# A change to a kernel

A Trainium2 kernel in raw Bass. Each change is traced through the code before it is run; then its result is given, and at the end why.

## The inputs

From the reference program:

~~~python
D_MODEL = 1024
BATCH = 1
SEQ = 512
DEPTH = 2
HEAD_DIM = 64
D_MIX = D_MODEL
RWKV_HEADS = (3 * D_MIX) // (8 * HEAD_DIM)
D_RWKV = RWKV_HEADS * HEAD_DIM
ATTN_HEADS = (3 * D_MIX) // (8 * HEAD_DIM)
D_ATTN = ATTN_HEADS * HEAD_DIM
D_CONV = D_MIX - D_RWKV - D_ATTN
DECAY_LORA = 32
ICLR_LORA = 32
GATE_LORA = 64
CONV_WIDTH = 31
DILATED_PATTERNS = ((128, 1), (512, 4), (2048, 16))
ATTN_BLOCK = 128
D_FF = 2816
NORM_EPS = 1e-6
RWKV_GN_EPS = 64e-5
CONV_LN_EPS = 1e-5
D_SHIFT = 3 * D_RWKV + DECAY_LORA + ICLR_LORA + GATE_LORA
D_IN = D_SHIFT + 3 * D_ATTN + 2 * D_CONV
N_A = DEPTH // 2
N_B = DEPTH - N_A
MEM_LEN = 256
MEM_HEADS = 4
MEM_DH = D_MODEL // (2 * MEM_HEADS)
MEM_WIDTH = MEM_HEADS * MEM_DH
GLA_HEADS = 4
GLA_DV = D_MODEL // (2 * GLA_HEADS)
GLA_DK = GLA_DV // 2
GLA_QK = GLA_HEADS * GLA_DK
GLA_V = GLA_HEADS * GLA_DV
GLA_RANK = 16
GLA_TAU = 16.0
GLA_CHUNK = 64
NSA_HEADS = 8
NSA_GROUPS = 2
NSA_HPG = NSA_HEADS // NSA_GROUPS
CMP_BLOCK = 32
EPS = 1e-6
def setup_inputs(seed=0):
    out = dict(first_inputs(seed))
    for name, value in second_inputs(seed + 1).items():
        if name != "x":
            out[name + "_2"] = value
    return out
def setup_inputs(seed=0):
    import zlib
    import numpy as np
    out = dict(_drawn_inputs(seed))
    spreads = {}
    factors = {'rwkv_w2': 3.643,
     'rwkv_ln_b': 5.383,
     'attn_q_norm': 4.761,
     'attn_k_norm': 4.672,
     'conv_dw_b': 2.773,
     'conv_ln_b': 5.671,
     'g_mix_2': 4.487,
     'g_ffn_2': 3.788,
     'g_mem_2': 8.0,
     'conv_b_2': 8.0,
     'a_b_alpha_2': 8.0,
     'a_g_head_2': 8.0,
     'g_kv_2': 8.0,
     'pe_k_2': 8.0,
     'pe_v_2': 34.752,
     'g_final_2': 7.939}
    for name, (base, spread) in spreads.items():
        noise = np.random.default_rng([zlib.crc32(name.encode()), seed]).standard_normal(out[name].shape)
        drawn = base * np.exp(spread * noise) if base else spread * noise
        out[name] = __import__('jax').numpy.asarray(drawn.astype(out[name].dtype))
    for name, factor in factors.items():
        out[name] = (out[name] * factor).astype(out[name].dtype)
    return out
~~~

## The kernel

This version passes the check below. Parts that the changes do not touch are left out, as marked.

~~~python
import math
from contextlib import ExitStack, contextmanager
from dataclasses import dataclass
from typing import Any
import numpy as np
import concourse.bass as bass
from concourse import mybir
F32 = mybir.dt.float32
F32R = mybir.dt.float32r
ALU = mybir.AluOpType
ACT = mybir.ActivationFunctionType
AX = mybir.AxisListType
P = 128
D = 1024
T = 512
NT = T // P
KD = D // P
FF = 2816
KF = FF // P
# ... lines 20 to 25 left out
CV = 2
TAPS = 31
# ... lines 28 to 31 left out
NORMED_FIRST = 12
# ... lines 33 to 36 left out
HALF = T // 2
QUARTER = KD // 2 * P
SHIFTED = 10
NGC = T // GC
NCMP = 31
NEG = -1e30
def columns(widths):
    at, out = 0, {}
# ... lines 45 to 85 left out
class Phases:
# ... lines 87 to 90 left out
    def phase(self, *names):
        nc = self.nc
        own = self.FIRST + self.SIZE * (self.n % 2)
# ... lines 94 to 96 left out
        with ExitStack() as ctx:
            sems = [ctx.enter_context(nc.semaphore(f"{n}_{self.n}", num=own + i)) for i, n in enumerate(names)]
            block = ctx.enter_context(nc.Block())
# ... lines 100 to 102 left out
            yield (block, *sems)
@dataclass
class Product:
# ... lines 106 to 127 left out
    def place(self, i):
        return i if self.order is None else self.order[i]
    def paired_next(self):
        return self.kind == "residual" and self.next_gain is not None and self.next.kind == "gated"
# ... lines 132 to 138 stand in the diff
    def makes_beside(self, i):
        if self.kind != "projected" or self.next is None or self.next.gain is None:
# ... lines 141 to 152 stand in the diff
    return out
def residual(weights, source, factor, next_gain):
    return Product("residual", weights, KD, source, factor=factor, next_gain=next_gain)
def projected(weights, m, source, dst, n=T, gain=None, same_norm=False, beside=(), order=None, heads=False, decays=False, arranges=False):
    return Product("projected", weights, m, source, n=n, dst=dst, gain=gain, same_norm=same_norm, beside=beside, order=order, heads=heads, decays=decays, arranges=arranges)
class Core:
    SLOTS = 3
    SLOT = 4 * QUARTER
# ... lines 161 to 167 left out
    AT_TEMPS = AT_SMALL + SMALL
    N_TEMPS = max(align(NCB), 8 * T + 8)
    AT_WORK = AT_TEMPS + N_TEMPS
# ... lines 171 to 178 stand in the diff
    AT_BIG = AT_WORK + 53 * T
    AT_MIX = AT_BIG + align(M_IN * (T + 1))
    def __init__(self, nc, ctx, dram):
        self.nc, self.dram, self.phases, self.chains = nc, dram, Phases(nc), 0
        base = -(-nc.sbuf_base // 32) * 32
        at = lambda name, shape, offset, dt=F32: nc.alloc_sbuf_tensor_at(name, shape, dt, offset=base + 4 * offset)
# ... lines 185 to 192 left out
        self.masks = at("masks", [P, NCB], self.AT_TEMPS)
        self.tile_raw = at("raw_tiles", [P, self.SLOTS, self.SLOT], self.AT_WORK)
        self.tile_lo = at("tile_lo", [P, self.SLOTS, self.SLOT], self.AT_WORK, F32R)
# ... lines 196 to 204 stand in the diff
        self.hid_lo = at("hid_lo", [P, KF // 2, T], self.AT_HID + KF // 2 * T, F32R)
        self.turn_raw = at("turn_raw", [P, KD // 2, 4 * HALF], self.AT_TURN + 4 * (KD // 2) * HALF)
        self.open_squared = at("open_squared", [P, KD, T], self.AT_HID)
        self.fresh = at("fresh", [P, KD, T], self.AT_SUM_HI)
# ... lines 209 to 219 left out
        (self.par2_landed, self.consts_landed, self.par1_landed, self.half_landed, self.half_hi, self.half_split,
         self.cleared) = (ctx.enter_context(nc.semaphore(name, num=222 + KD + k)) for k, name in enumerate(opening))
        self.slot_sems = [[ctx.enter_context(nc.semaphore(f"raw_slot{r}_{s}", num=100 + 4 * s + r)) for r in range(4)] for s in range(2)]
# ... lines 223 to 245 left out
        at = j + first
# ... lines 247 to 251 left out
    def chain(self, products, source, gain=None, at_start=(), prefetched=0):
        nc, banks, R = self.nc, self.banks, self.SLOTS
        landed = self.slot_sems[self.chains % 2]
# ... lines 255 to 258 left out
        if source == "x":
            turns, fed, summed_sets = KD // 2, KD, 1
        for k, p in enumerate(products):
# ... lines 262 to 283 left out
            if p.kind == "gated":
                pairs += p.m
                tapped += 3 * p.m + 1 if p.taps is not None else 0
            beside += len(p.beside)
            p.beside_landed = 16 * beside
            frees += len(p.blocked) if p.kind == "gated" else p.m
        units = [(p, i) for p in products for i in range(p.m)]
        last = len(units) - 1
        is_pair = lambda u: 0 <= u <= last and units[u][0].kind == "gated"
# ... lines 293 to 299 stand in the diff
            if p.kind == "gated":
                self.multiplied_before.append(multiplied_so_far)
                multiplied_so_far += 6 if in_blocks(u) else 1
            frees += in_blocks(u) or not is_pair(u)
            self.frees.append(frees)
        bank_read = lambda u: (own["prod_ready"], units[u][0].pairs + units[u][1] + 1) if is_pair(u) and not in_blocks(u) else (bank_free, self.frees[u])
        names = ("unit_done", "multiplied", "hi_ready", "tile_split", "bank_free", "added_up", "sum_hi_ready", "sum_split", "kept", "read_out", "up_made",
# ... lines 307 to 310 left out
        with self.phases.phase(*names) as (block, *sems):
# ... lines 312 to 316 left out
            nth = lambda u: self.nth_blocked[units[u][0].pairs + units[u][1]]
            @block.sync
            def _(sp):
# ... lines 320 to 323 left out
                for u, (p, i) in enumerate(units):
                    name, at, kc = p.weights
                    if u >= prefetched:
                        if u >= R:
                            sp.wait_ge(unit_done, u - R + 1)
                        n = self.SLOT if p.kind == "gated" else kc * P
                        sp.dma_start(self.tile_raw[:, u % R, 0:n], self.weight_part(name, at, p.stride * i)).then_inc(landed[u % R], 16)
# ... lines 331 to 350 left out
            def _(pe):
# ... lines 352 to 364 left out
                def tile(u, p, i):
                    hi, lo = self.sources(p.source)
                    ready = own["hid_ready"] if p.source == "hid" else src_ready
                    bank = banks[u % 2][:, 0:p.n]
# ... lines 369 to 377 left out
                    mm.then_inc(unit_done, 1)
                    if i == 0 and p.normed:
                        sum_of_squares(p)
                def straight_pair(u, p, i):
                    up_bank, gate_bank = self.whole_banks(u)
                    one = lambda at, block, j: at[:, block * QUARTER + j * P:block * QUARTER + (j + 1) * P]
                    opens = source == "x" and u == 0
                    if opens:
                        pe.wait_ge(self.half_split, 1)
                    for bank, blocks in ((gate_bank, (0, 1)), (up_bank, (3, 2))):
                        if not (opens and blocks[0] == 0):
                            pe.wait_ge(tile_split, u + 1)
                        for c in range(KD):
# ... lines 391 to 395 left out
                            nc.tensor.matmul(bank, wh, self.src_lo[:, c, :], start=False, stop=False)
                            mm = nc.tensor.matmul(bank, wl, self.src_hi[:, c, :], start=False, stop=(c == KD - 1))
                        mm.then_inc(multiplied if blocks[0] == 0 else unit_done, 1)
                        if blocks[0] == 0 and p.normed and i == (1 if u < 2 and source == "x" else 0):
                            sum_of_squares(p)
                def pair(u, p, i):
                    s, before = self.nth_blocked[p.pairs + i], self.multiplied_before[p.pairs + i]
                    half = lambda at, k: at[:, k * HALF:(k + 1) * HALF]
# ... lines 404 to 410 stand in the diff
                        for j in range(KD // 2):
                            (wh, wl), (hi, lo) = weights(block, j), by(j)
                            nc.tensor.matmul(bank, wh, hi, start=start and j == 0, stop=False, skip_group_check=True)
                            nc.tensor.matmul(bank, wh, lo, start=False, stop=False, skip_group_check=True)
                            mm = nc.tensor.matmul(bank, wl, hi, start=False, stop=(j == KD // 2 - 1), skip_group_check=True)
# ... lines 416 to 434 stand in the diff
                        pe.wait_ge(*bank_read(u - 2))
                    if p.in_blocks(i):
                        pair(u, p, i)
# ... lines 438 to 446 left out
            @block.scalar
            def _(act):
                def split_hi(u):
                    act.wait_ge(landed[u % R], 16 * (u // R + 1))
# ... lines 451 to 461 stand in the diff
                    act.wait_ge(self.consts_landed, 16)
                    nc.scalar.activation(rstd, banks[7][:, 0:p.n], ACT.Ln, bias=self.c("eps6"), scale=1.0 / D).then_inc(logged, 1)
                    act.wait_ge(logged, p.rstds)
                    nc.scalar.activation(rstd, rstd, ACT.Exp, scale=-0.5).then_inc(rstd_ready, 1)
                if source == "x":
                    self.open_activations(act, own, landed[0])
                else:
                    for k in range(KD):
                        nc.scalar.activation(self.hid_hi[:, k, :], self.mix[:, k, :], ACT.Copy).then_inc(src_hi_ready, 1)
                        if k == 0:
                            split_hi(0)
                for u, (p, i) in enumerate(units):
                    if u < last and not (source == "x" and u == 1):
                        split_hi(u + 1)
                    if p.in_blocks(i):
# ... lines 477 to 489 stand in the diff
                    if source == "x" and u < 4:
                        self.turns_hi(act, own, p, i)
                    if source == "x" and u == 0:
                        split_hi(2)
                    if i == 0 and p.normed:
# ... lines 495 to 508 left out
            @block.vector
            def _(dve):
                v = nc.vector
                def split_lo(u):
                    dve.wait_ge(hi_ready, u + 1)
                    if in_blocks(u):
# ... lines 515 to 526 stand in the diff
                    for k in range(KD):
                        dve.wait_ge(src_hi_ready, k + 1)
                        v.tensor_tensor(self.hid_lo[:, k, :], self.mix[:, k, :], self.hid_hi[:, k, :].bitcast(F32), ALU.subtract).then_inc(src_ready, 1)
                        if k == 0:
                            split_lo(0)
# ... lines 532 to 540 stand in the diff
                    if is_pair(u - 1):
# ... lines 542 to 561 stand in the diff
                        dve.wait_ge(unit_done, u + 1)
                        v.tensor_tensor(p.dst[:, p.place(i), 0:p.n], banks[u % 2][:, 0:p.n], self.rstd_of(p), ALU.mult).then_inc(bank_free, 1)
                    made = p.makes_beside(i)
                    for c in made:
# ... lines 566 to 605 left out
    def norm_heads(self, dve, own, p, i):
        n = i - 4 - NORMED_FIRST
        if 0 <= n < self.HEAD_CHUNKS and n % 2:
            for m in (n - 1, n):
                one = self.pj(p.place(NORMED_FIRST + m))
# ... lines 611 to 614 left out
    def shift_tokens(self, pool, own, p):
        g, shifted = self.nc.gpsimd, own["shifted"]
        step = self.units("ring", 4, 1)[:, 0, :]
        pool.wait_ge(own["bank_free"], p.tiles + 1)
        g.memset(self.proj[:, :, 0:1], 0.0).then_inc(shifted, 1)
        for n in range(SHIFTED):
# ... lines 621 to 623 left out
            g.tensor_tensor(step, self.proj[:, c, 0:T], self.pj(c), ALU.subtract).then_inc(shifted, 1)
# ... lines 625 to 630 left out
    def prepared_memory(self, cc):
        one = lambda mem, i: self.units(mem, i, 1)[:, 0, :]
# ... lines 633 to 694 left out
    def prepare_vectors(self, dve, own, p, i):
        v, prepared = self.nc.vector, own["prepared"]
        ends = self.small[:, 0:RW * NCH].rearrange("p (c n) -> p c n", c=RW)
        for cc, first in enumerate(PREPARED_AT):
# ... lines 699 to 728 left out
            if i == first + 5:
# ... lines 730 to 734 left out
                v.scalar_tensor_tensor(val, sums[1][:, :], -1.0 / HD, val, ALU.mult, ALU.add).then_inc(prepared, 1)
# ... lines 736 to 753 left out
    def make_fresh(self, dve, own, p, c):
        one, fresh = self.make_source(p)
# ... lines 756 to 759 left out
        self.nc.vector.tensor_scalar(fresh[:, c % 2, :], one[:, c, :], p.gain[:, c:c + 1], None, ALU.mult).then_inc(own["made_fresh"], 1)
    def make_hi(self, act, own, p, c):
        one, fresh = self.make_source(p)
        hi, _ = self.sources(p.source)
        act.wait_ge(own["made_fresh"], p.made + c + 1)
        self.nc.scalar.activation(hi[:, c, :], fresh[:, c % 2, :], ACT.Copy).then_inc(own["made_hi"], 1)
# ... lines 766 to 769 left out
    def make_lo(self, dve, own, p, c):
        v = self.nc.vector
        one, fresh = self.make_source(p)
        hi, lo = self.sources(p.source)
        dve.wait_ge(own["made_hi"], p.made + c + 1)
        v.tensor_tensor(lo[:, c, :], fresh[:, c % 2, :], hi[:, c, :].bitcast(F32), ALU.subtract).then_inc(own["src_ready"], 1)
        if p.source == "mem":
            total = self.mem_temps[:, 3, :]
            dve.wait_ge(own["made_squared"], c + 1)
            if c == 0:
                v.tensor_copy(total, self.mem_temps[:, 2, :]).then_inc(own["made_sum"], 1)
            else:
                dve.wait_ge(own["made_sum"], c)
                v.tensor_tensor(total, total, self.mem_temps[:, 2, :], ALU.add).then_inc(own["made_sum"], 1)
    def pair_banks(self, u):
        first, carried, single = (self.banks[n] for n in ((1, 4, 5) if u % 2 else (0, 2, 3)))
        return first[:, 0:HALF], carried[:, 0:HALF], (single[:, 0:HALF], single[:, HALF:T])
# ... lines 787 to 812 stand in the diff
        prod = self.temps[:, 4 + n % 2, :]
        return prod[:, 0:HALF], prod[:, HALF:T]
    def keep_carried(self, act, own, u, p, i):
        n = p.pairs + i
        s, before = self.nth_blocked[n], self.multiplied_before[n]
        if n >= 2:
            act.wait_ge(own["hid_ready"], n - 1)
        act.wait_ge(own["multiplied"], before + 1)
        self.nc.scalar.activation(self.kept_halves(n)[1], self.pair_banks(u)[1], ACT.Copy).then_inc(own["kept"], 1)
    def keep_first(self, act, own, u, p, i):
# ... lines 823 to 835 stand in the diff
        tile = self.weight_part(name, at, 0)
        chunk = lambda k: sp.dma_start(self.x[:, k, :], dram["x"][:, k, :]).then_inc(self.x_landed[k], 16)
        sp.dma_start(self.par2[:, :], dram["par2"]).then_inc(self.par2_landed, 16)
        sp.dma_start(self.tile_raw[:, 0, 0:half], tile[:, 0:half]).then_inc(self.half_landed, 16)
        for k in range(4):
            chunk(k)
        sp.dma_start(self.tile_raw[:, 0, half:2 * half], tile[:, half:2 * half]).then_inc(landed, 16)
# ... lines 843 to 849 left out
    def open_sum(self, dve, own):
        v = self.nc.vector
        dve.wait_ge(own["x_squared"], 2)
        v.tensor_tensor(self.squares, self.open_squared[:, 0, :], self.open_squared[:, 1, :], ALU.add).then_inc(own["sum_done"], 1)
        for k in range(2, KD):
            dve.wait_ge(own["x_squared"], k + 1)
            dve.wait_ge(own["sum_done"], k - 1)
            v.tensor_tensor(self.squares, self.squares, self.open_squared[:, k, :], ALU.add).then_inc(own["sum_done"], 1)
        dve.wait_ge(self.consts_landed, 16)
        dve.wait_ge(self.par1_landed, 16)
    def open_activations(self, act, own, landed):
        nc, half = self.nc, self.SLOT // 2
# ... lines 862 to 864 left out
        nc.scalar.activation(self.tile_hi[:, 0, 0:half], self.tile_raw[:, 0, 0:half], ACT.Copy).then_inc(self.half_hi, 1)
        for k in range(KD):
            act.wait_ge(own["next_ready"], k + 1)
            nc.scalar.activation(self.src_hi[:, k, :], self.fresh[:, k, :], ACT.Copy).then_inc(own["next_hi"], 1)
            if k == 4:
                act.wait_ge(landed, 16)
                nc.scalar.activation(self.tile_hi[:, 0, half:2 * half], self.tile_raw[:, 0, half:2 * half], ACT.Copy).then_inc(own["hi_ready"], 1)
            if k >= KD // 2:
                self.open_square(act, own, k - KD // 2)
    def open_source(self, dve, own, gain):
        v, half = self.nc.vector, self.SLOT // 2
# ... lines 876 to 878 left out
        for k in range(KD + 1):
# ... lines 880 to 882 left out
            if k:
                dve.wait_ge(own["next_hi"], k)
                v.tensor_tensor(self.src_lo[:, k - 1, :], self.fresh[:, k - 1, :], self.src_hi[:, k - 1, :].bitcast(F32), ALU.subtract).then_inc(own["src_ready"], 1)
            if k == 0:
                dve.wait_ge(self.half_hi, 1)
                split(slice(0, half)).then_inc(self.half_split, 1)
            if k == 5:
                dve.wait_ge(own["hi_ready"], 1)
                split(slice(half, 2 * half)).then_inc(own["tile_split"], 1)
    def turns_hi(self, act, own, p, i):
        for j in p.turned_at(i):
            act.wait_ge(own["turned"], p.turns + j + 1)
            self.nc.scalar.activation(self.turn_hi[:, j, :], self.turn_raw[:, j, :], ACT.Copy).then_inc(own["turn_hi_ready"], 1)
    def make_turns(self, dve, own, p, i):
        v, step = self.nc.vector, own["turn_step"]
        half = lambda at, k: at[:, k * HALF:(k + 1) * HALF]
        dve.wait_ge(own["next_ready"], p.fresh + KD)
        for j in p.turned_at(i):
            early, late, raw, n = self.fresh[:, j, :], self.fresh[:, KD // 2 + j, :], self.turn_raw[:, j, :], p.turns + j
# ... lines 902 to 906 left out
            v.tensor_tensor(half(raw, 2), half(late, 0), half(raw, 0), ALU.subtract).then_inc(own["turned"], 1)
# ... lines 908 to 922 left out
    def add_residual(self, dve, own, p, i, u, between):
        v, bank, levelled = self.nc.vector, self.banks[u % 2], self.temps[:, 6, :]
        one, squared = self.x[:, i, :], self.temps[:, 3, :]
        dve.wait_ge(own["unit_done"], u + 1)
        if p.by_rstd:
            if p.added + i:
                dve.wait_ge(own["x_added"], p.added + i)
            v.tensor_tensor(levelled, bank[:, :], self.temps[:, 2, :], ALU.mult).then_inc(own["bank_free"], 1)
            dve.wait_ge(own["bank_free"], self.frees[u])
            v.scalar_tensor_tensor(one, levelled, float(p.factor), one, ALU.mult, ALU.add).then_inc(own["x_added"], 1)
        else:
            v.scalar_tensor_tensor(one, bank[:, :], float(p.factor), one, ALU.mult, ALU.add).then_inc(own["bank_free"], 1)
        if p.next_gain is not None:
            dve.wait_ge(*self.x_ready(own, p, i, u))
            fresh = self.fresh_of(p, i)
            v.tensor_scalar(fresh, one, p.next_gain[:, i:i + 1], None, ALU.mult).then_inc(own["next_ready"], 1)
            dve.wait_ge(own["next_hi"], p.fed + i + 1)
            v.tensor_tensor(self.src_lo[:, i, :], fresh, self.src_hi[:, i, :].bitcast(F32), ALU.subtract).then_inc(own["src_ready"], 1)
        between()
        if p.squared:
            dve.wait_ge(own["x_squared"], p.squares_before + i + 1)
            if i == 0:
                v.tensor_copy(self.squares, squared).then_inc(own["sum_done"], 1)
            else:
                dve.wait_ge(own["sum_done"], p.sums + i)
                v.tensor_tensor(self.squares, self.squares, squared, ALU.add).then_inc(own["sum_done"], 1)
    def open_gate(self, act, own, p, i):
        n = p.pairs + i
        one = self.temps[:, n % 2, :]
# ... lines 952 to 961 left out
        self.nc.vector.tensor_tensor(self.temps[:, n % 2, 0:HALF], self.pair_banks(u)[2][0], self.kept_halves(n)[0], ALU.add).then_inc(own["read_out"], 1)
# ... lines 963 to 967 left out
        self.nc.vector.tensor_tensor(gate[:, HALF:T], self.pair_banks(u)[0], self.kept_halves(n)[0], ALU.add).then_inc(own["read_out"], 1)
# ... lines 969 to 973 left out
    def level_gate(self, dve, own, p, i, source):
        v, n, at, rstd = self.nc.vector, p.pairs + i, p.offset + i, self.rstd_of(p)
        gate, raw, taps_done = self.temps[:, n % 2, :], self.gate_room[:, n % 2, :], own["taps_done"]
# ... lines 977 to 1021 left out
    def attention_pairs(self, pairs, scale, values=(), finish=False, ahead=None):
        nc, banks = self.nc, self.banks
        units = [(c, i, b) for c, pair in enumerate(pairs) for i in reversed(range(NT)) for b in range(len(pair["sets"]))]
        n, nb = len(units), len(pairs[0]["sets"])
        SE = self.units("arena", 22, 8).rearrange("p (s e) t -> p s e t", e=2)
# ... lines 1027 to 1038 left out
        with self.phases.phase(*names) as (block, *sems):
# ... lines 1040 to 1104 left out
            def _(act):
# ... lines 1106 to 1110 left out
                for s in range(n + 3):
                    if s < n:
                        for e in range(2):
                            act.wait_ge(biased, 2 * s + e + 1)
                            one = SE[:, s % 4, e, 0:keys[s]]
# ... lines 1116 to 1130 left out
            def _(pool):
                for u in range(n):
                    c, i, b = units[u]
                    pool.wait_ge(inverted, (2 if pairs[c].get("gates") is not None else 1) * (u + 1))
                    one = SE[:, u % 4, 0, 0:keys[u]]
                    nc.gpsimd.tensor_scalar(one, one, rec[:, 2 * u:2 * u + 1], None, ALU.mult).then_inc(normed_p, 1)
            @block.vector
            def _(dve):
# ... lines 1139 to 1145 left out
                def invert(u):
# ... lines 1147 to 1155 left out
                    one = SE[:, u % 4, 1, 0:keys[u]]
# ... lines 1157 to 1193 left out
    def p1(self, name, at=0, n=1):
# ... lines 1195 to 1202 left out
    def rwkv_chunks(self):
# ... lines 1204 to 1231 left out
        taps = [(j, c) for j in reversed(range(TAPS)) for c in range(CV)]
        names = ("multiplied", "kept_v", "kept_a", "stepped_0", "stepped_1", "added_0", "added_1", "ends_scaled", "term_ready", "added",
                 "y_ready", "squared", "var_sum")
        with self.phases.phase(*names) as (block, multiplied, kept_v, kept_a, stepped_0, stepped_1, added_0, added_1, ends_scaled, term_ready, added,
# ... lines 1236 to 1241 left out
            def _(pe):
                behind = None
                def half(at, lhs, rhs, e, c):
# ... lines 1245 to 1248 left out
                def product(name, cc, lhs, rhs, skip=0):
                    nonlocal behind
                    at = (name, cc)
                    if at in ring and ring.index(at) >= 5:
                        last = ring[ring.index(at) - 5]
# ... lines 1254 to 1271 left out
                def step(e, c):
# ... lines 1273 to 1460 left out
    def dilated_attention(self, ahead):
        vt = self.units("arena", 15, 3).rearrange("p u t -> p (u t)").rearrange("p (n f) -> p n f", f=AT * P)
        bias = self.units("arena", 6, 6)
        pairs = []
# ... lines 1465 to 1478 left out
    def load_ahead(self, sp, name, first, kc, n):
        landed = self.slot_sems[self.chains % 2]
        for j in range(n):
            sp.dma_start(self.tile_raw[:, j, 0:kc * P], self.weight_part(name, first, j)).then_inc(landed[j], 16)
    def finish_sums(self, pe, own, s):
        nc, bank = self.nc, self.banks[7]
# ... lines 1485 to 1521 left out
    def finish_vectors(self, dve, own, s):
# ... lines 1523 to 1526 left out
        if s == 1:
            dve.wait_ge(own["conv_mean"], 1)
            for c in range(CV):
                v.scalar_tensor_tensor(acc[:, c, :], self.banks[7][:, :], -1.0 / (CV * P), acc[:, c, :], ALU.mult, ALU.add).then_inc(own["conv_centred"], 1)
        if s in (5, 6, 7):
# ... lines 1532 to 1536 left out
            v.scalar_tensor_tensor(y[:, cc, :], y[:, cc, :], self.p1("ln_b", cc), bonus, ALU.add, ALU.add).then_inc(y_scaled, 1)
# ... lines 1538 to 1544 left out
    def conv_terms(self, act, taps, first, n, term_ready, added):
        z, acc, slots = self.conv_memory()
        for k in range(first, min(first + n, len(taps))):
# ... lines 1548 to 1554 left out
            else:
                self.nc.scalar.activation(slots[k % 4][:, 0:T - late], z[:, c, 0:T - late], ACT.Copy, scale=w).then_inc(term_ready, 1)
    def conv_sums(self, pool, taps, term_ready, added):
        _, acc, slots = self.conv_memory()
        for k, (j, c) in enumerate(taps):
# ... lines 1560 to 1563 left out
            else:
                if k >= CV:
                    pool.wait_ge(added, k - CV + 1)
                self.nc.gpsimd.tensor_tensor(acc[:, c, late:], acc[:, c, late:], slots[k % 4][:, 0:T - late], ALU.add).then_inc(added, 1)
    def first_mixers(self, layer):
        self.rwkv_chunks()
        self.dilated_attention(ahead=("w_out", layer * KD, KD, 2))
    def layer_products(self, layer):
# ... lines 1572 to 1578 stand in the diff
    def p2(self, name, at=0, n=1):
        a = PC2[name] + at
        return self.par2[:, a:a + n]
    def memory_products(self, layer):
        at = 19 * (T + 1)
# ... lines 1584 to 1587 left out
    def memory_attention(self, first, done, gla=False, nsa=False, ahead=None):
        nc, banks, scale = self.nc, self.banks, P ** -0.5
        n = 4 * NT
        SE, ET = (self.units(mem, at, 2).rearrange("p u t -> p (u t)").rearrange("p (s t) -> p s t", t=MEM_T)
# ... lines 1592 to 1596 left out
        with self.phases.phase(*names) as (block, *sems):
            own = dict(zip(names, sems))
            (scored, biased, exped, inverted, weighted, turned, copied_a, copied_v, weighed, out_done, values_turned, values_copied) = sems[0:12]
# ... lines 1600 to 1656 left out
            def _(act):
                for s in range(n + 5):
# ... lines 1659 to 1661 left out
                    if s < n:
                        act.wait_ge(biased, s + 1)
                        one = SE[:, s % 4, :]
# ... lines 1665 to 1765 left out
    def gla_units(self):
        flat = lambda w, f: self.units(*w).rearrange("p u t -> p (u t)").rearrange("p (n f) -> p n f", f=f)
        S = self.units("arena", 20, 8).rearrange("p u t -> p (u t)").rearrange("p (c n f) -> p c n f", c=2, f=P)
# ... lines 1769 to 1772 left out
        at = (2 * (c // 4 % 2) + cc) * P
# ... lines 1774 to 1776 left out
        Kh, Vt, S, A = self.gla_units()
# ... lines 1778 to 1832 left out
    def gla_activations(self, act, own, s, n):
# ... lines 1834 to 1837 left out
        if s == 0:
            act.wait_ge(own["kt_turned"], 1)
            nc.scalar.activation(Kh[:, :, 0:P], by_tile(banks[4]), ACT.Copy).then_inc(own["kt_copied_a"], 1)
        if s == 1:
            for h in (0, 2):
                act.wait_ge(own["v_turned"], h + 1)
                nc.scalar.activation(Vt[:, :, h * P:(h + 1) * P], by_tile(banks[4 + h]), ACT.Copy).then_inc(own["v_copied_a"], 1)
# ... lines 1845 to 1856 left out
    def gla_vectors(self, dve, own, s):
        v, banks = self.nc.vector, self.banks
        Kh, Vt, S, A = self.gla_units()
# ... lines 1860 to 1869 left out
        if s in (3, 4, 6, 7):
            first = 4 * (s - 3 - s // 5)
            for c in range(first, min(first + 4, NGC - 1)):
                dve.wait_ge(own["kv_product"], 1 + c // 8)
                for cc in range(2):
# ... lines 1875 to 1877 left out
                    else:
                        dve.wait_ge(own["scanned"], 2 * c + cc - 1)
                        v.scalar_tensor_tensor(S[:, cc, c + 1, :], S[:, cc, c, :], ends[:, cc, c:c + 1], kv, ALU.mult, ALU.add).then_inc(own["scanned"], 1)
# ... lines 1881 to 1889 left out
        if s in (14, 15):
            for h in (2 * s - 28, 2 * s - 27):
                dve.wait_ge(own["stored"], h + 1)
                v.scalar_tensor_tensor(self.mix[:, h, :], o[:, h, :], self.p2("g_head"), self.pj(8 + h), ALU.mult, ALU.mult).then_inc(own["opened"], 1)
# ... lines 1894 to 1896 left out
                dve.wait_ge(own["opened"], h + 1)
                v.tensor_tensor(self.mix[:, h, :], self.mix[:, h, :], rs[:, h, :], ALU.mult)
    def gla_layer(self):
# ... lines 1900 to 1906 stand in the diff
        kv = self.big[:, at:at + 6 * T].rearrange("p (n t) -> p n t", t=T)
        w1_k, w1_v = by_token(self.mix), by_token(self.units("ring", 0, 8))
        w2 = self.units("ring", 8, 1)[:, 0, 0:2 * P].rearrange("p (n f) -> p n f", f=P)
# ... lines 1910 to 1929 left out
    def blocks_memory(self, n):
        at = 10 * (T + 1) + 6 * T
        z = (self.ring[:, 9 * T:9 * T + 32 * NCMP] if n else self.big[:, at:at + 32 * NCMP]).rearrange("p (j g b) -> p j g b", g=2, b=NCMP)
        steps = [self.units("arena", 12 + 2 * i + n, 1)[0:2 * NCMP, 0, 0:256] for i in range(5)]
# ... lines 1934 to 1947 left out
        for half in range(2):
# ... lines 1949 to 1951 left out
    def nsa_sums(self, pe, own, s):
# ... lines 1953 to 1994 left out
        if s in (16, 17):
            S = self.weights_memory()[1]
# ... lines 1997 to 2001 left out
    def nsa_activations(self, act, own, s):
# ... lines 2003 to 2011 left out
        if s in (13, 14):
            S = self.weights_memory()[1]
            half = S[:, 2 * (s - 13):2 * (s - 12)].rearrange("p c i e w -> p (c i e) w")
# ... lines 2015 to 2020 left out
    def nsa_vectors(self, dve, own, s):
        v, banks, chain, cmp_chain, W = self.nc.vector, self.banks, own["chain"], own["cmp_chain"], GC
        bias, S, top, den, rec = self.weights_memory()
# ... lines 2024 to 2061 left out
                v.tensor_copy(out_k[r, w], banks[4][r, 0:NCMP]).then_inc(own["kept"], 1)
                v.tensor_copy(out_v[w, r], banks[5][0:NCMP, r]).then_inc(own["kept"], 1)
# ... lines 2064 to 2074 left out
        if s in (14, 15):
            g = s - 14
            steps = 6 + g * (3 + 2 * NT)
# ... lines 2078 to 2090 left out
    def nsa_layer(self):
# ... lines 2092 to 2097 left out
        pairs = []
# ... lines 2099 to 2132 left out
def build(nc, dram, parts=3):
    with ExitStack() as ctx:
        core = Core(nc, ctx, dram)
        p2 = lambda name, layer: core.p2(name, layer * KD, KD)
        core.chain(core.layer_products(0), source="x", gain=p2("norm_ffn1", 0), prefetched=1)
# ... lines 2138 to 2188 left out
        "down1": tiles_of(i["ffn1_w_down"], KF // 2),
        "w_in": tiles_of(i["w_in"], KD).reshape(2, M_IN, P, KD * P)[:, W_IN_ORDER].reshape(-1, P, KD * P),
# ... lines 2191 to 2195 left out
        "down3": tiles_of(i["w_down_2"], KF // 2),
# ... lines 2197 to 2218 left out
~~~

## The check

Each version is built for the chip and then run in the instruction-level simulator with its race detector on. The run must end, and the outputs must be finite and agree with the reference within bounds. A version can fail by a data race, a semaphore race, a deadlock, NaN or inf, wrong values, a read of memory that it has not written, or a refusal by the build. The simulator fills memory that was never written with NaN and refuses most reads of bytes that still belong to an earlier tile.

## Change 1, to the kernel above

~~~diff
--- before.py
+++ after.py
@@ -132,7 +132,7 @@
     def turned_at(self, i):
         if self.kind != "gated" or not self.normed:
             return ()
-        step = 1 if self.blocked == SLOW_BLOCKED else 2
+        step = 1 if self.blocked[0] > KD // 2 else 2
         return tuple(range(step * i, min(step * (i + 1), KD // 2)))
     def in_blocks(self, i):
         return self.kind == "gated" and i in self.blocked
@@ -141,12 +141,17 @@
             return ()
         first = 0 if self.next.source == "x" else 2
         return tuple(range(2 * (i - first), 2 * (i - first) + 2)) if first <= i < first + KD // 2 else ()
-EARLY_BLOCKED, SLOW_BLOCKED, LATE_BLOCKED = (3, 5, 7, 9), (5, 7, 9), (0, 2, 4, 6, 8, 10)
-def feed_forward(up, down, layer, factor, next_gain, taps=None, tap_bias=None, slow=False):
+EARLY_BLOCKED, OPEN_BLOCKED, LATE_BLOCKED = (3, 4, 6, 7, 9, 10), (5, 6, 8, 9), (0, 1, 3, 4, 6, 7, 9, 10)
+CONV_EARLY_BLOCKED, CONV_LATE_BLOCKED = (5, 7, 9), (0, 2, 4, 6, 8, 10)
+RING = 5
+def feed_forward(up, down, layer, factor, next_gain, taps=None, tap_bias=None, opens=False):
     half = KF // 2
     out = []
     for part in range(2):
-        blocked = LATE_BLOCKED if part else SLOW_BLOCKED if slow else EARLY_BLOCKED
+        if taps is not None:
+            blocked = CONV_LATE_BLOCKED if part else CONV_EARLY_BLOCKED
+        else:
+            blocked = LATE_BLOCKED if part else OPEN_BLOCKED if opens else EARLY_BLOCKED
         out.append(Product("gated", (up, layer * KF + part * half, KD), half, "x", same_norm=part == 1, blocked=blocked, offset=part * half, taps=taps, tap_bias=tap_bias))
         out.append(Product("residual", (down, layer * 2 * KD + part, half), KD, "hid", stride=2, factor=factor, by_rstd=True,
                            next_gain=next_gain if part else None, squared=part == 1))
@@ -171,8 +176,8 @@
     AT_HI = AT_WORK + SLOTS * SLOT
     AT_SRC = AT_HI + 2 * SLOT
     AT_SUM_HI = AT_SRC + 2 * KD * T
-    AT_SUM = AT_SUM_HI + SLOT
-    AT_HID = AT_SUM + SLOT
+    AT_SUM = AT_SUM_HI + RING * QUARTER
+    AT_HID = AT_SUM + RING * QUARTER
     AT_TURN = AT_HID + KF * T
     AT_END = AT_TURN + 2 * 4 * (KD // 2) * HALF
     AT_MEM = AT_WORK + 38 * T + T
@@ -196,9 +201,9 @@
         self.tile_hi = at("tile_hi", [P, 2, self.SLOT], self.AT_HI, F32R)
         self.src_hi = at("src_hi", [P, KD, T], self.AT_SRC, F32R)
         self.src_lo = at("src_lo", [P, KD, T], self.AT_SRC + KD * T, F32R)
-        self.sum_raw = at("sum_raw", [P, self.SLOT], self.AT_SUM)
-        self.sum_lo = at("sum_lo", [P, self.SLOT], self.AT_SUM, F32R)
-        self.sum_hi = at("sum_hi", [P, self.SLOT], self.AT_SUM_HI, F32R)
+        self.sum_raw = at("sum_raw", [P, RING, QUARTER], self.AT_SUM)
+        self.sum_lo = at("sum_lo", [P, RING, QUARTER], self.AT_SUM, F32R)
+        self.sum_hi = at("sum_hi", [P, RING, QUARTER], self.AT_SUM_HI, F32R)
         self.turn_hi = at("turn_hi", [P, KD // 2, 4 * HALF], self.AT_TURN, F32R)
         self.turn_lo = at("turn_lo", [P, KD // 2, 4 * HALF], self.AT_TURN + 4 * (KD // 2) * HALF, F32R)
         self.hid_hi = at("hid_hi", [P, KF // 2, T], self.AT_HID, F32R)
@@ -293,7 +298,6 @@
         in_blocks = lambda u: 0 <= u <= last and units[u][0].in_blocks(units[u][1])
         self.nth_blocked = {n: k for k, n in enumerate(p.pairs + i for p, i in units if p.in_blocks(i))}
         self.unit_blocked = [u for u in range(last + 1) if in_blocks(u)]
-        assert not any(in_blocks(u) and in_blocks(u + 1) for u in range(last))
         self.multiplied_before, self.frees = [], []
         multiplied_so_far = frees = 0
         for u, (p, i) in enumerate(units):
@@ -404,7 +408,7 @@
                     first_bank, carried, single = self.pair_banks(u)
                     one = lambda at, block, j: at[:, block * QUARTER + j * P:block * QUARTER + (j + 1) * P]
                     straight = lambda block, j: (one(self.tile_hi[:, u % 2, :], block, j), one(self.tile_lo[:, u % R, :], block, j))
-                    combined = lambda block, j: (one(self.sum_hi, block, j), one(self.sum_lo, block, j))
+                    combined = lambda block, j: (self.sum_place(self.sum_hi, s, block)[:, j * P:(j + 1) * P], self.sum_place(self.sum_lo, s, block)[:, j * P:(j + 1) * P])
                     source = lambda c, k: (half(self.src_hi[:, c, :], k), half(self.src_lo[:, c, :], k))
                     turn = lambda j, k: (half(self.turn_hi[:, j, :], k), half(self.turn_lo[:, j, :], k))
                     def product(bank, weights, block, by, start):
@@ -416,19 +420,21 @@
                         return mm
                     if i == p.blocked[0]:
                         pe.wait_ge(own["turn_ready"], p.turns + KD // 2)
-                    pe.wait_ge(sum_split, 2 * s + 1)
+                    pe.wait_ge(sum_split, 4 * s + 1)
                     product(carried, combined, 0, lambda j: turn(j, 3), True).then_inc(multiplied, 1)
                     pe.wait_ge(tile_split, u + 1)
                     product(first_bank, straight, 0, lambda j: source(j, 0), True).then_inc(multiplied, 1)
                     product(single[0], straight, 1, lambda j: source(4 + j, 0), True).then_inc(multiplied, 1)
                     pe.wait_ge(kept, 4 * s + 1)
+                    pe.wait_ge(sum_split, 4 * s + 2)
                     product(carried, combined, 1, lambda j: source(4 + j, 1), False).then_inc(multiplied, 1)
-                    pe.wait_ge(sum_split, 2 * s + 2)
+                    pe.wait_ge(sum_split, 4 * s + 3)
                     pe.wait_ge(kept, 4 * s + 2)
                     product(first_bank, combined, 2, lambda j: turn(j, 0), False).then_inc(multiplied, 1)
                     pe.wait_ge(read_out, 2 * s + 1)
                     product(single[1], straight, 2, lambda j: turn(j, 2), True).then_inc(multiplied, 1)
                     pe.wait_ge(read_out, 2 * s + 2)
+                    pe.wait_ge(sum_split, 4 * s + 4)
                     product(first_bank, combined, 3, lambda j: turn(j, 1), False).then_inc(unit_done, 1)
                 for u, (p, i) in enumerate(units):
                     if u >= 2:
@@ -451,11 +457,9 @@
                     if u >= 2:
                         act.wait_ge(unit_done, u - 1)
                     nc.scalar.activation(self.tile_hi[:, u % 2, 0:width(u)], self.tile_raw[:, u % R, 0:width(u)], ACT.Copy).then_inc(hi_ready, 1)
-                def split_sums_hi(u):
-                    for half in range(2):
-                        act.wait_ge(added_up, 4 * nth(u) + 3 + half)
-                        at = slice(2 * half * QUARTER, 2 * (half + 1) * QUARTER)
-                        nc.scalar.activation(self.sum_hi[:, at], self.sum_raw[:, at], ACT.Copy).then_inc(sum_hi_ready, 1)
+                def split_sum_hi(u, k):
+                    act.wait_ge(added_up, 4 * nth(u) + (1, 3, 2, 4)[k])
+                    nc.scalar.activation(self.sum_place(self.sum_hi, nth(u), k), self.sum_place(self.sum_raw, nth(u), k), ACT.Copy).then_inc(sum_hi_ready, 1)
                 def rstd_now(p):
                     rstd = self.rstd_of(p)
                     act.wait_ge(summed, p.rstds)
@@ -477,13 +481,22 @@
                         self.keep_carried(act, own, u, p, i)
                         if is_pair(u - 1):
                             self.hidden_hi(act, own, *units[u - 1])
+                        if in_blocks(u + 1):
+                            split_sum_hi(u + 1, 0)
                         self.keep_first(act, own, u, p, i)
-                        self.keep_late(act, own, u, p, i)
+                        self.keep_late(act, own, u, p, i, 0)
+                        if in_blocks(u + 1):
+                            split_sum_hi(u + 1, 1)
+                            split_sum_hi(u + 1, 2)
+                        self.keep_late(act, own, u, p, i, 1)
+                        if in_blocks(u + 1):
+                            split_sum_hi(u + 1, 3)
                     else:
                         if is_pair(u - 1):
                             self.hidden_hi(act, own, *units[u - 1])
                         if in_blocks(u + 1):
-                            split_sums_hi(u + 1)
+                            for k in range(4):
+                                split_sum_hi(u + 1, k)
                     if source == "x" and u == 0:
                         for k in range(KD // 2, KD):
                             self.open_square(act, own, k)
@@ -515,12 +528,14 @@
                         dve.wait_ge(added_up, 4 * (nth(u) + 1))
                     v.tensor_tensor(self.tile_lo[:, u % R, 0:width(u)], self.tile_raw[:, u % R, 0:width(u)],
                                     self.tile_hi[:, u % 2, 0:width(u)].bitcast(F32), ALU.subtract).then_inc(tile_split, 1)
-                def split_sums_lo(u, half):
-                    if in_blocks(u):
-                        at = slice(2 * half * QUARTER, 2 * (half + 1) * QUARTER)
-                        dve.wait_ge(sum_hi_ready, 2 * nth(u) + half + 1)
-                        v.tensor_tensor(self.sum_lo[:, at], self.sum_raw[:, at], self.sum_hi[:, at].bitcast(F32),
-                                        ALU.subtract).then_inc(sum_split, 1)
+                def split_sums_lo(u, ks):
+                    for k in ks if in_blocks(u) else ():
+                        lo, raw, hi = (self.sum_place(at, nth(u), k) for at in (self.sum_lo, self.sum_raw, self.sum_hi))
+                        dve.wait_ge(sum_hi_ready, 4 * nth(u) + k + 1)
+                        v.tensor_tensor(lo, raw, hi.bitcast(F32), ALU.subtract).then_inc(sum_split, 1)
+                def add_weights(u, steps):
+                    for k in steps if in_blocks(u) else ():
+                        self.add_weight(dve, own, landed[u % R], u, *units[u], k)
                 if source == "x":
                     self.open_source(dve, own, gain)
                 else:
@@ -532,9 +547,9 @@
                 for u, (p, i) in enumerate(units):
                     if is_pair(u - 1):
                         self.multiply_gate(dve, own, u - 1, *units[u - 1])
-                    if in_blocks(u + 1):
-                        self.add_weights(dve, own, landed[(u + 1) % R], u + 1, *units[u + 1])
-                    if u < last and not (source == "x" and u == 1):
+                    joined = in_blocks(u) and in_blocks(u + 1)
+                    add_weights(u + 1, (0,) if joined else range(4))
+                    if u < last and not joined and not (source == "x" and u == 1):
                         split_lo(u + 1)
                     if source == "x" and u == 0:
                         self.open_sum(dve, own)
@@ -542,20 +557,27 @@
                         self.hidden_lo(dve, own, *units[u - 1])
                     if p.in_blocks(i):
                         self.first_half(dve, own, u, p, i)
+                        if joined:
+                            add_weights(u + 1, (1,))
+                            split_sums_lo(u + 1, (0,))
+                            add_weights(u + 1, (2,))
                         self.scale_gate(dve, own, u, p, i)
+                        if joined:
+                            add_weights(u + 1, (3,))
+                            split_lo(u + 1)
+                            split_sums_lo(u + 1, (1, 2, 3))
                         continue
                     if p.kind == "gated":
                         if p.turned_at(i):
                             self.make_turns(dve, own, p, i)
                         if source == "x" and u == 0:
                             split_lo(2)
-                        split_sums_lo(u + 1, 0)
-                        split_sums_lo(u + 1, 1)
+                        split_sums_lo(u + 1, range(4))
                         self.scale_straight(dve, own, u, p, i)
                         continue
-                    split_sums_lo(u + 1, 0)
+                    split_sums_lo(u + 1, (0, 1))
                     if p.kind == "residual":
-                        self.add_residual(dve, own, p, i, u, lambda u=u: split_sums_lo(u + 1, 1))
+                        self.add_residual(dve, own, p, i, u, lambda u=u: split_sums_lo(u + 1, (2, 3)))
                     else:
                         if i == 0:
                             dve.wait_ge(rstd_ready, p.rstds)
@@ -787,26 +809,31 @@
     def whole_banks(self, u):
         up, gate = (1, 5) if u % 2 else (0, 3)
         return self.banks[up][:, :], self.banks[gate][:, :]
-    def add_weights(self, dve, own, landed, u, p, i):
-        v, s, R = self.nc.vector, self.nth_blocked[p.pairs + i], self.SLOTS
-        added_up = own["added_up"]
+    def sum_place(self, at, s, k):
+        return at[:, (4 * s + k) % RING, :]
+    def add_weight(self, dve, own, landed, u, p, i, step):
+        v, s, R, added_up = self.nc.vector, self.nth_blocked[p.pairs + i], self.SLOTS, own["added_up"]
         raw = lambda block: self.tile_raw[:, u % R, block * QUARTER:(block + 1) * QUARTER]
-        total = lambda block: self.sum_raw[:, block * QUARTER:(block + 1) * QUARTER]
-        dve.wait_ge(landed, 16 * (u // R + 1))
-        if p.normed and i == p.blocked[0]:
-            dve.wait_ge(own["turned"], p.turns + KD // 2)
-        if s:
-            dve.wait_ge(own["multiplied"], self.before_blocked(s - 1) + 1)
-        v.tensor_tensor(total(0), raw(3), raw(2), ALU.add).then_inc(added_up, 1)
-        if s:
-            dve.wait_ge(own["multiplied"], self.before_blocked(s - 1) + 5)
-        dve.wait_ge(added_up, 4 * s + 1)
-        v.tensor_tensor(total(2), total(0), raw(0), ALU.subtract).then_inc(added_up, 1)
-        dve.wait_ge(added_up, 4 * s + 2)
-        v.tensor_tensor(total(1), raw(1), total(2), ALU.subtract).then_inc(added_up, 1)
-        if s:
-            dve.wait_ge(own["unit_done"], self.unit_blocked[s - 1] + 1)
-        v.tensor_tensor(total(3), raw(0), raw(3), ALU.subtract).then_inc(added_up, 1)
+        total = lambda k: self.sum_place(self.sum_raw, s, k)
+        if step == 0:
+            dve.wait_ge(landed, 16 * (u // R + 1))
+            if p.normed and i == p.blocked[0]:
+                dve.wait_ge(own["turned"], p.turns + KD // 2)
+            if s >= 2:
+                dve.wait_ge(own["unit_done"], self.unit_blocked[s - 2] + 1)
+            v.tensor_tensor(total(0), raw(3), raw(2), ALU.add).then_inc(added_up, 1)
+        if step == 1:
+            if s:
+                dve.wait_ge(own["multiplied"], self.before_blocked(s - 1) + 4)
+            dve.wait_ge(added_up, 4 * s + 1)
+            v.tensor_tensor(total(2), total(0), raw(0), ALU.subtract).then_inc(added_up, 1)
+        if step == 2:
+            dve.wait_ge(added_up, 4 * s + 2)
+            v.tensor_tensor(total(1), raw(1), total(2), ALU.subtract).then_inc(added_up, 1)
+        if step == 3:
+            if s:
+                dve.wait_ge(own["multiplied"], self.before_blocked(s - 1) + 5)
+            v.tensor_tensor(total(3), raw(0), raw(3), ALU.subtract).then_inc(added_up, 1)
     def before_blocked(self, s):
         return self.multiplied_before[{k: n for n, k in self.nth_blocked.items()}[s]]
     def kept_halves(self, n):
@@ -823,13 +850,12 @@
         n = p.pairs + i
         act.wait_ge(own["multiplied"], self.multiplied_before[n] + 2)
         self.nc.scalar.activation(self.kept_halves(n)[0], self.pair_banks(u)[0], ACT.Copy).then_inc(own["kept"], 1)
-    def keep_late(self, act, own, u, p, i):
+    def keep_late(self, act, own, u, p, i, k):
         n = p.pairs + i
         _, carried, single = self.pair_banks(u)
-        for k, bank in enumerate((carried, single[1])):
-            act.wait_ge(own["multiplied"], self.multiplied_before[n] + 4 + 2 * k)
-            act.wait_ge(own["read_out"], 2 * self.nth_blocked[n] + 1 + k)
-            self.nc.scalar.activation(self.kept_halves(n)[0], bank, ACT.Copy).then_inc(own["kept"], 1)
+        act.wait_ge(own["multiplied"], self.multiplied_before[n] + 4 + 2 * k)
+        act.wait_ge(own["read_out"], 2 * self.nth_blocked[n] + 1 + k)
+        self.nc.scalar.activation(self.kept_halves(n)[0], (carried, single[1])[k], ACT.Copy).then_inc(own["kept"], 1)
     def open_loads(self, sp, p, landed):
         dram, half = self.dram, self.SLOT // 2
         name, at, _ = p.weights
@@ -1572,7 +1598,7 @@
         gains = lambda n: self.p2(n, layer * KD, KD)
         w_in = projected(("w_in", layer * M_IN, KD), M_IN, "x", self.proj[:, :, 1:T + 1], beside=self.masks_load(),
                          order=W_IN_ORDER, heads=True)
-        return *feed_forward("gu1", "down1", layer, 0.5, gains("norm_mix"), slow=layer == 0), w_in
+        return *feed_forward("gu1", "down1", layer, 0.5, gains("norm_mix"), opens=layer == 0), w_in
     def layer_end(self, layer, next_gain):
         w_out = residual(("w_out", layer * KD, KD), "mix", 1.0, self.p2("norm_ffn2", layer * KD, KD))
         return w_out, *feed_forward("gu2", "down2", layer, 0.5, next_gain)
@@ -1900,7 +1926,7 @@
         self.memory_attention(12, [self.mix[:, 4 + c, :] for c in range(4)], gla=True, ahead=("a_out", 0, KD, 2))
     def conv_ffn(self, layer, next_gain):
         taps = [self.p2("cw", (3 * layer + j) * KF, KF) for j in range(3)]
-        return feed_forward("gu3", "down3", layer, 1.0, next_gain, taps, self.p2("cb", layer * KF, KF), slow=True)
+        return feed_forward("gu3", "down3", layer, 1.0, next_gain, taps, self.p2("cb", layer * KF, KF))
     def nsa_places(self):
         by_token = lambda u: u.rearrange("p u t -> p (u t)").rearrange("p (j f) -> p j f", f=256)
         at = 10 * (T + 1)
~~~

### Trace

1. The diff, hunk by hunk.
- `turned_at`: step 1 where `blocked[0] > 4`, else 2.
- Blocked lists: adjacent indices (3,4), (6,7), (9,10), (5,6), (8,9), (0,1); the tap products keep the old lists under new names.
- Layout: `AT_SUM` and `AT_HID` move by `RING * QUARTER` = 2560 floats per buffer, formerly 2048. `sum_raw`, `sum_lo` and `sum_hi` become five slots of 512.
- The assert against neighbouring blocked units goes.
- PE: `combined` reads ring slots; four `sum_split` counts per blocked unit.
- ACT: `split_sum_hi(u, k)`, interleaved with the `keep_late` calls.
- DVE: `split_sums_lo(u, ks)`, `add_weights(u, steps)` and the `joined` path.
- `add_weight` has four steps; `keep_late` takes `k`; `slow` becomes `opens`.

2. Turns. `KF // 2` is 11 and `KD // 2` is 4. `EARLY_BLOCKED[0]` is 3, so step 2 makes j 0..3 at i = 0, 1. `OPEN_BLOCKED[0]` and `CONV_EARLY_BLOCKED[0]` are 5, so step 1 makes them at i = 0..3. All turns come from straight units before the first blocked one. This holds.

3. Space. From `AT_WORK`: 6144 + 4096 + 8192 + 5120 + 11264 + 8192 = 43008 floats, formerly 41984. `AT_MIX` starts at 27136 plus 23·513 = 11799 aligned to 11800, and with eight T chunks ends at 43032. So `AT_END` stays below an extent the kernel already had. The place of `gate_room` is left out. `turn_lo` now reaches over more of `mix`, but a chain started from `mix` splits all eight chunks into `hid` before the unit loop, while turns come later.

4. Does `fresh` still fit over the sum buffers? It is 4096 floats from `AT_SUM_HI`, which now has 5120. Its last readers are `make_turns`, and step 0 waits `turned` at `p.turns + KD // 2` for the first blocked unit. The opposite direction, a later residual writing `fresh`, follows `unit_done` of a residual behind those matmuls. MATMULs complete in program order, as the Trainium skill's TensorE page says.

5. Ring reuse. The slot is (4s + k) % 5. s = 0 has 0,1,2,3; s = 1 has 4,0,1,2; s = 2 has 3,4,0,1. The former owner of (s, 0) is (s-2, 3); of (s, k) with k ≥ 1 it is (s-1, k-1).
- Step 0 waits `unit_done` of `unit_blocked[s - 2]`, incremented by the product with combined 3.
- Step 1 writes `total(2)`, formerly combined 1, the fourth `multiplied`; it waits +4.
- Step 2 writes `total(1)`, formerly combined 0, the first; it is behind the same +4.
- Step 3 writes `total(3)`, formerly combined 2, the fifth; it waits +5.
`sum_hi` is written only after the matching `added_up`, so it inherits these orders.

6. Counts. `added_up` 1,2,3,4 stand for totals 0,2,1,3. The tuple `(1, 3, 2, 4)[k]` matches k = 0,1,2,3. `sum_hi_ready` and `sum_split` go up in k order: 4·nth + k + 1. PE waits 4s+1, +2, +3, +4 before combined 0, 1, 2, 3. Each semaphore has one incrementing engine.

7. Can a joined pair deadlock? Take i = 3 and 4 as u and u+1.
- DVE: `multiply_gate(u-1)`, step 0, `hidden_lo(u-1)`, `first_half(u)`, step 1, lo 0, step 2, `scale_gate(u)`, step 3, `split_lo(u+1)`, lo 1..3.
- ACT: `split_hi(u+1)`, `keep_carried`, `hidden_hi(u-1)`, hi 0, `keep_first`, late 0, hi 1, hi 2, late 1, hi 3.
Hi 0 needs step 0, already issued. Late 0 needs `read_out` 2s+1. Hi 1 needs step 2, which needs `multiplied` +4 and lo 0, whose hi precedes `keep_first`. PE reaches +4 with `kept` 4s+1 and sums made earlier. Late 1 needs `read_out` 2s+2, which depends on late 0 and +5. Part of `scale_gate` is left out, but no cycle appears. At the second unit, `split_hi` waits for the first unit's completion, which needs no later ACT instruction.

8. Banks. Adjacent units take 0,2,3 and 1,4,5, hence disjoint; the u-2 `bank_read` wait covers the same parity. `kept_halves` alternates with n % 2, and `keep_carried` waits `hid_ready` n-1.

9. In-place writes. `sum_lo` and `sum_raw` are the same bytes. Which DVE reads of a raw sum must finish before its lo is written? `total(0)` is read by step 1; `total(2)` is read by step 2.
Formerly both halves of the hi split waited `added_up` 3 or 4, so every lo write followed both reads by a semaphore. Now hi 0 waits only `added_up` 4·nth+1.
On an unjoined path `split_lo(u + 1)` comes first and waits `added_up, 4 * (nth(u) + 1)`, which closes the case. For k = 2, the lo sequence first waits hi 1, which follows `added_up` +3, so step 2 has completed.

10. The joined path issues `add_weights(u + 1, (1,))` and directly `split_sums_lo(u + 1, (0,))`. For s = 1:
- Step 1 waits `multiplied` +4 and `added_up` 5, reads slot 4 (`total(0)`) and slot 0's bytes come into `total(2)` at slot (4+2) % 5 = 1. Correction: `total(2)` of s = 1 is in slot 1; slot 0 belongs to `total(1)`.
- It increments `added_up` to 6 on completion.
- Lo 0 waits `sum_hi_ready` 5. ACT raised this from `added_up` 5, before step 1 could be known complete. Lo 0 then writes slot 4.
No wait for `added_up` 6 precedes that write. The read of slot 4 by step 1 and its overwrite are two VectorE instructions with no semaphore between them.

11. Does queue order suffice? The Trainium skill's VectorE page says that without a hold the next instruction can start before the earlier one has finished, and that DRAIN is not a visibility fence; both instructions here start on partition 0, so a hold is not evident. ScalarE and VectorE queues are strict FIFO, so a streaming read ahead of a later write is likely harmless in values. The kernel itself guards such pairs: `split_lo` waits all four `added_up` solely because DVE sums read the bytes it overwrites, and `add_residual` waits `x_added` before rewriting `levelled`. The new path omits the corresponding wait. Whether the detector counts a same-engine overwrite is not settled by the printed lines.

12. Weighing. Ring reuse, counts, banks and wait cycles all close. The one open place is lo 0 over `total(0)` after step 1, met first at the opening chain's units 5 and 6, with values probably right. The forecast is that the race detector objects to this unordered pair, with a pass nearly as likely should queue order count for it.

Verdict before the run: it fails with a data race (chance of passing: 50 in 100).

### Result

The version passed the check. It also gave the right result on a Trainium2 chip.

## Why change 1 passed

A near version failed with a data race:

~~~text
RaceCondition: Single-core race (core 0)
READ(sum_raw_61) without proper synchronization with prior op WRITE(sum_lo_62) which is DVE instruction #76, but this READ is only synchronized with DVE instructions through #74.
Prior Instruction I-4051 : DVE TensorTensor wait:S[sum_hi_ready_1]>=5 out=[dt.float32r@sum_lo_62_set+2048:[[2560, 128], [1, 512]]] in=[dt.float32@sum_raw_61_set+2048:[[2560, 128], [1, 512]], dt.float32@sum_hi_63_set+2048:[[2560, 128], [1, 512]]] op=AluOpType.subtract  update:S[sum_split_1]++1
[cut]
~~~

From that version to this one:

~~~diff
--- before.py
+++ after.py
@@ -557,9 +557,9 @@
                         self.hidden_lo(dve, own, *units[u - 1])
                     if p.in_blocks(i):
-                        if joined:
-                            split_sums_lo(u + 1, (0,))
                         self.first_half(dve, own, u, p, i)
                         if joined:
-                            add_weights(u + 1, (1, 2))
+                            add_weights(u + 1, (1,))
+                            split_sums_lo(u + 1, (0,))
+                            add_weights(u + 1, (2,))
                         self.scale_gate(dve, own, u, p, i)
                         if joined:
~~~

The place that the near version broke is the ring slot of total 0 in a joined pair, because `sum_lo` and `sum_raw` share bytes. For s = 1, total 0 is in slot (4·1 + 0) % 5 = 4. Step 1 reads it in `total(2), total(0), raw(0)`, and low split 0 overwrites it in place. The passing order is `add_weights(u + 1, (1,))`, then `split_sums_lo(u + 1, (0,))`, so the raw sum is read before the split replaces it.

The near version split first and ran steps 1 and 2 after `first_half`. Its message fits: the prior write waits `sum_hi_ready_1` >= 5, which is 4·1 + 0 + 1, and starts at +2048, which is 4·512 elements. The reader's line is cut, but in the printed code step 1 is the only instruction that reads this slot of `sum_raw` between that split and the slot's next write. Its wait, `added_up` 4s + 1, covers the raw sum and not the later split. Even with a wait it would read the low part instead of the raw sum, so `total(2)` would be wrong (values not run).

The rule behind the message is that a VectorE read after a VectorE write needs a wait that covers the write or an explicit drain; which of the two has to come first is a dataflow rule, from the code. The remaining read-then-overwrite has no semaphore in the passing version, where low split 0 itself reads the same slot that it overwrites. The accepted simulator run and the correct chip run cover this pair, each for its own side; they do not show that such a pair is safe in general.

The trace in hindsight. Step 12 went wrong: "the race detector objects to this unordered pair". Step 10 found the right two instructions and their order, but "no wait for `added_up` 6 precedes that write" was then treated as a fault. The pair is an older read followed by a younger write on one engine. Step 11 leaned on the VectorE page's warning, whose measured cases are reads that follow a write and get stale data; it names no overwrite overtaking an older read. The same step cited strict FIFO and called the values likely right, then left the checker's rule open. It also took the wait in `split_lo` as evidence that this pair needs a semaphore; in this kernel this pair passed without one.

The more useful question was visible in the code: does step 1 read `total(0)` before `split_sums_lo(u + 1, (0,))` replaces it? It does. The recounted slots, floats and semaphore values of steps 3, 5 and 6 agree with the code.

To carry over. When a change interleaves in-place splits with sums that read the same slot, check that every read of the raw value is issued before the split. On VectorE, guard a read after a write with a wait that covers the write or an explicit drain, and do not take an unguarded overwrite after an older read as safe from this pass, in which the split itself reads the slot that it overwrites.
